# A change to a kernel

A Trainium2 kernel in raw Bass. Each change is traced through the code before it is run; then its result is given, and at the end why.

## The inputs

From the reference program:

~~~python
D_MODEL = 1024
BATCH = 1
SEQ = 1024
DEPTH = 1
DEC_BATCH = 8
DEC_SEQ = 4
PAST_LEN = 4096
PAGE_SIZE = 128
MLA_HEADS = 16
QK_NOPE = 64
QK_ROPE = 32
V_HEAD = 64
Q_LORA = 384
KV_LORA = 256
ROPE_THETA = 10000.0
Q_BLOCK = 128
ATTN_SCALE = (QK_NOPE + QK_ROPE) ** -0.5
SSM_EXPAND = 2
D_INNER = SSM_EXPAND * D_MODEL
SSM_HEADDIM = 64
SSM_HEADS = D_INNER // SSM_HEADDIM
SSM_GROUPS = 4
SSM_STATE = 128
CONV_WIDTH = 4
CONV_DIM = D_INNER + 2 * SSM_GROUPS * SSM_STATE
SSD_CHUNK = 256
D_FF = ((8 * D_MODEL // 3 + 255) // 256) * 256
ALPHA = (2.0 * DEPTH) ** 0.25
BETA = (8.0 * DEPTH) ** -0.25
IN_SPLITS = (Q_LORA, KV_LORA, QK_ROPE, D_INNER, CONV_DIM, SSM_HEADS, 2 * D_MODEL)
IN_OFFSETS = tuple(sum(IN_SPLITS[:i + 1]) for i in range(len(IN_SPLITS) - 1))
D_IN_PROJ = sum(IN_SPLITS)
kernel_name = "hybrid_mla_ssd_gated_deepnorm_step"
~~~

The reference program's inputs, by name, type and shape:

~~~text
x_prompt: float32 [1, 1024, 1024]
x_sample: float32 [8, 4, 1024]
cache_ckv: float32 [1, 320, 128, 256]
cache_kpe: float32 [1, 320, 128, 32]
state_ssm: float32 [1, 8, 32, 64, 128]
state_conv: float32 [1, 8, 3, 3072]
page_table: int32 [8, 32]
w_in: float32 [1, 1024, 7872]
b_gate: float32 [1, 2048]
q_norm_g: float32 [1, 384]
kv_norm_g: float32 [1, 256]
w_uq: float32 [1, 384, 1536]
w_ukv: float32 [1, 256, 2048]
conv_w: float32 [1, 4, 3072]
conv_b: float32 [1, 3072]
dt_bias: float32 [1, 32]
a_log: float32 [1, 32]
d_skip: float32 [1, 32]
ssm_norm_g: float32 [1, 2048]
w_branch_a: float32 [1, 1024, 1024]
w_branch_b: float32 [1, 2048, 1024]
w_out: float32 [1, 1024, 1024]
ln1_g: float32 [1, 1024]
ln1_b: float32 [1, 1024]
w_ffn_gate: float32 [1, 1024, 2816]
w_ffn_up: float32 [1, 1024, 2816]
w_ffn_down: float32 [1, 2816, 1024]
ln2_g: float32 [1, 1024]
ln2_b: float32 [1, 1024]
~~~

## The kernel

This version passes the check below. Parts that the changes do not touch are left out, as marked.

~~~python
from contextlib import ExitStack, contextmanager
import math
import numpy as np
import concourse.bass as bass
from concourse import mybir
F32 = mybir.dt.float32
F32R = mybir.dt.float32r
BF16 = mybir.dt.bfloat16
I32 = mybir.dt.int32
ALU = mybir.AluOpType
ACT = mybir.ActivationFunctionType
AX = mybir.AxisListType.X
P = 128
D_MODEL, SEQ, NB, NT = 1024, 1024, 8, 4
NS = NB * NT
TOK = SEQ + NS
CH = TOK // 3
HEADS, NOPE, ROPE, VH = 16, 64, 32, 64
QH = NOPE + ROPE
QL, KL = 384, 256
PAGE, PAST = 128, 4096
NPG = PAST // PAGE
DI, SH, SP_, SG, SN = 2048, 32, 64, 4, 128
# ... lines 24 to 26 left out
SCALE = QH ** -0.5
KT = D_MODEL // P
C_Q, C_KV, C_PE = 0, QL, QL + KL
# ... lines 30 to 33 left out
UNIT = 1024
RAW, SPLIT = 4, 2
class Tally:
    def __init__(self, sem):
        self.sem, self.n, self.loops = sem, 0, []
# ... lines 39 to 43 left out
    def adds(self, by):
        self.n += by
        return by
    def next(self, by=1):
        self.n += by
        return self.value()
    def same(self):
        return self.value()
    def held(self, by=1):
        self.n += by
        return self.value(by)
# ... lines 55 to 71 left out
TS = 88
LEAD = 6
# ... lines 74 to 86 stand in the diff
    s = np.arange(NS)
    same = (s[:, None] // NT == s[None, :] // NT)
    c["causal_s"] = np.zeros((P, NS))
# ... lines 90 to 105 left out
    parts = [c[n].reshape(P, -1).astype(np.float32) for n in names]
    where, at = {}, 0
# ... lines 108 to 115 left out
def build(nc, a, o, stop=99, debug=None):
    sems = {}
    taken = {"yt_full0": ("x_full0", 48), "yt_full1": ("x_full1", 32), "gt_full0": ("st_full", 48),
             "gt_full1": ("rope_full", 32), "tok_stored": ("x_stored", 32),
             "tok_turned": ("x_turned", 9), "g_hi": ("x_hi", 9), "g_split": ("x_split", 9),
             "affine_ready": ("keys_turned", 9), "scaled": ("keys_out", 9), "centred": ("crow_turned", 6),
# ... lines 122 to 129 stand in the diff
             "weights_turned": ("da_ready", 1), "keys_turned4": ("conv_done0", 12),
# ... lines 131 to 137 stand in the diff
        if name not in sems:
            sems[name] = nc.alloc_semaphore(name)
        return sems[name]
# ... lines 141 to 152 left out
        if debug is not None and name in debug:
# ... lines 154 to 167 left out
    raw = fixed("raw", [P, RAW, UNIT])
    whi = [fixed(f"whi{s}", [P, UNIT], F32R) for s in range(SPLIT)]
    wlo = [fixed(f"wlo{s}", [P, UNIT], F32R) for s in range(SPLIT)]
    table, where, _ = constants()
    cst = fixed("cst", [P, table.shape[1]])
    vecs = fixed("vecs", [P, 96])
    dskip = fixed("dskip", [P, DI // P])
    epsc = fixed("epsc", [P, 4])
    xhi = fixed("xhi", [P, KT, TOK], F32R)
    xlo = fixed("xlo", [P, KT, TOK], F32R)
    floor = fixed.at
    def const(name):
        at, n = where[name]
        return cst[:, at:at + n]
    ident, ones = const("ident"), const("ones")
    V_GATE, V_QN, V_KVN, V_SSM, V_L1G, V_L1B, V_L2G, V_L2B, V_END = 0, 16, 19, 21, 37, 45, 53, 61, 69
    ps = nc.alloc_psum_tensor("ps", [P, 8, 512], F32)
    def out3(b, n=P):
        return ps[0:n, 3 * b:3 * b + 3, 0:CH]
    def thirds(ap):
        return ap.rearrange("p (c n) -> p c n", c=3)
# ... lines 189 to 191 left out
    d_q = scratch("d_q", [HEADS, QH, TOK])
    d_k = scratch("d_k", [HEADS, NOPE, SEQ])
    d_v = scratch("d_v", [HEADS, P, SEQ // P * VH])
    d_kr = scratch("d_kr", [ROPE, TOK])
    d_kvs = scratch("d_kvs", [KL, NS])
# ... lines 197 to 201 left out
    w_in = a["w_in"][0]
# ... lines 203 to 205 left out
    ar = Arena(floor)
# ... lines 207 to 210 left out
    ar = Arena(floor)
    small = ar("small", [P, TOK])
    cq = ar("cq", [P, 3, TOK])
    ckv = ar("ckv", [P, 2, TOK])
    qn_hi, qn_lo = ar("qn_hi", [P, 3, TOK], F32R), ar("qn_lo", [P, 3, TOK], F32R)
    kn_hi, kn_lo = ar("kn_hi", [P, 2, TOK], F32R), ar("kn_lo", [P, 2, TOK], F32R)
    rope_t = ar("rope_t", [P, 2, TOK])
    sq = ar("sq", [P, 2, TOK])
    rs = ar("rs", [P, 2, TOK])
# ... lines 220 to 229 stand in the diff
    HG = SH // SG
    at_conv = floor + 6 * 64 * (-(-TOK * 4 // 64))
    NCONV = CONV // P
    ar = Arena(floor)
# ... lines 234 to 241 left out
    ar = Arena(at_conv)
# ... lines 243 to 263 left out
    ar = Arena(at_z)
# ... lines 265 to 271 left out
    ar = Arena(at_st)
# ... lines 273 to 275 left out
    ar = Arena(at_cw)
# ... lines 277 to 279 left out
    ar = Arena(at_cv)
# ... lines 281 to 283 left out
    ar = Arena(at_so)
    s_new = [ar(f"s_new{b}", [P, 4, P]) for b in range(NEWS)]
    assert ar.at <= at_ccol
    ar = Arena(at_ccol)
    s_xe[1] = ar("s_xe1", [P, HG, SP_])
    assert ar.at <= at_crow
    ar = Arena(at_crow)
# ... lines 291 to 294 left out
    ar = Arena(at_xo)
# ... lines 296 to 298 left out
    ar = Arena(low)
# ... lines 300 to 320 left out
    NBK = NPG // 2
    prb, prt = ar("prb", [P, NBK + 1, P]), ar("prt", [P, NBK + 1, P])
    oseq = ar("oseq", [P, NB, KL])
    ar = Arena(at_kvt)
# ... lines 325 to 327 left out
    ar = Arena(at_kvt)
# ... lines 329 to 331 left out
    ar = Arena(low)
# ... lines 333 to 341 left out
    ar = Arena(at_g)
# ... lines 343 to 347 left out
    ar = Arena(low)
# ... lines 349 to 357 left out
    part, gnorm = ar("part", [P, TOK]), [rsrow, ar("gnorm1", [P, TOK])]
    ar = Arena(low)
# ... lines 360 to 377 left out
    def _(sp):
        k = Counts()
        for name, by in credit.items():
            sp.sem_inc(sem(name), by)
        first = where["ones"][0] + where["ones"][1]
        sp.dma_start(cst[:, 0:first], a["table"][:, 0:first]).then_inc(sem("ident_full"), 16)
        unit = [0]
        def weights(pieces):
            s = unit[0] % RAW
            if unit[0] >= RAW:
                sp.wait_ge(sem("unit_split"), k["unit_split"].next())
            for view, src in pieces:
                sp.dma_start(view(raw[:, s]), src).then_inc(sem(f"raw_full{s}"), k[f"raw_full{s}"].adds(16))
            unit[0] += 1
        def columns(n):
            return lambda r: r.rearrange("p (k n) -> p k n", n=n)
        def tile_of(w, col, n=P):
            return w[:, bass.ds(col, n)].rearrange("(k p) n -> p k n", p=P)
# ... lines 396 to 400 left out
        for name, at, n in (("b_gate", V_GATE, 16), ("q_norm_g", V_QN, 3), ("kv_norm_g", V_KVN, 2),
                            ("ssm_norm_g", V_SSM, 16), ("ln1_g", V_L1G, 8), ("ln1_b", V_L1B, 8),
                            ("ln2_g", V_L2G, 8), ("ln2_b", V_L2B, 8)):
# ... lines 404 to 408 left out
        def small_unit():
            def part(j):
                return lambda r: r.rearrange("p (k n) -> p k n", n=P)[:, :, 32 * j:32 * j + 32]
# ... lines 412 to 424 stand in the diff
                weights([(lambda r: r[:, 0:3 * 2 * QH].rearrange("p (k n) -> p k n", k=3),
                          tile_of(w_uq, (i * 4 + j) * 2 * QH, 2 * QH))])
# ... lines 427 to 431 left out
        sp.wait_ge(sem("unit_done"), 14)
# ... lines 433 to 443 left out
        sp.wait_ge(sem("stored"), 48)
# ... lines 445 to 503 left out
                        sp.wait_ge(sem("stored"), 80)
# ... lines 505 to 513 left out
        sp.wait_ge(sem("unit_done"), 74)
# ... lines 515 to 602 left out
        for i in range(9):
            n = P if i < 8 else NS
            sp.wait_ge(sem("left_read"), k["left_read"].next())
            sp.wait_ge(sem("right_read"), k["right_read"].next())
            dst = o["y_prompt"][0, i * P:i * P + n, :] if i < 8 else o["y_sample"].rearrange("b t d -> (b t) d")
            sp.dma_start(dst, ytok[i][0:n, :]).then_inc(sem("tok_stored"), k["tok_stored"].adds(16))
        sp.wait_ge(sem("tok_stored"), k["tok_stored"].same())
    @block.gpsimd
    def _(pool):
        k = Counts()
        pool.memset(epsc[:, 0:1], 1e-6)
# ... lines 614 to 629 stand in the diff
                with looped(pool, turns, {k["unit_split"]: 4, k["unit_hi"]: 4, k["unit_done"]: 4} |
                            {k[f"raw_full{s}"]: 16 for s in range(RAW)}):
                    for u in range(first, first + RAW):
                        split(u % RAW, u % SPLIT)
            for u in range(end - rest, end):
                split(u % RAW, u % SPLIT)
# ... lines 636 to 650 stand in the diff
            pool.wait_ge(sem("unit_done"), k["unit_done"].next())
            src = raw[:, u % RAW].rearrange("p (k h c n) -> p k h c n", k=2, h=4, n=NOPE)
            hi, lo = (t[s][:, :].rearrange("p (k c h n) -> p k h c n", k=2, h=4, n=NOPE) for t in (whi, wlo))
            for j in range(2):
                last = pool.tensor_tensor(hi[:, j], src[:, j], ones[:, 0:1].unsqueeze(2).unsqueeze(3).broadcast_to([P, 4, 2, NOPE]), ALU.mult)
            last.then_inc(sem("unit_hi"), k["unit_hi"].adds(1))
            pool.wait_ge(sem("unit_hi"), k["unit_hi"].same())
# ... lines 658 to 665 stand in the diff
            split_keys_and_values(u, u % SPLIT)
        split_units(18, UNITS[2] + NCONV + 2)
# ... lines 668 to 729 left out
    def _(pe):
# ... lines 731 to 742 left out
        pe.transpose(ps[:, 6, 0:V_END], rows[:, :], ident[0:V_END, 0:V_END])
        pe.wait_ge(sem("drow_wide"), 1)
# ... lines 745 to 754 stand in the diff
                for c, (at, width) in enumerate(chunks):
                    last = pe.matmul(ps[0:m, 3 * b + c, 0:width], w(j), x[:, j, at:at + width],
# ... lines 757 to 796 stand in the diff
                pe.transpose(ps[0:n, 6 + i % 2, j * P:(j + 1) * P], ckv[:, j, i * P:i * P + n], ident[:, :])
            last = pe.transpose(ps[0:n, 6 + i % 2, KL:KL + ROPE], small[R0:R1, i * P:i * P + n], ident[R0:R1, R0:R1])
            last.then_inc(sem("keys_turned"), k["keys_turned"].adds(1))
        def keys_and_values(s):
# ... lines 801 to 807 stand in the diff
                for t in range(4 * half, 4 * half + 4):
                    if t % 2 == 0 and s:
                        pe.wait_ge(sem("v_read"), k["v_read"].next())
                    for i in range(6):
                        j, part = divmod(i, 3)
                        x, w = ((kn_hi, hi), (kn_lo, hi), (kn_hi, lo))[part]
                        last = pe.matmul(ps[:, VBANK[t // 2], t % 2 * 256:t % 2 * 256 + 256], x[:, j, t * P:(t + 1) * P], w[:, j * 512 + 256:(j + 1) * 512],
                                         start=i == 0, stop=i == 5)
# ... lines 816 to 828 stand in the diff
        pe.wait_ge(sem("keys_out"), k["keys_out"].next(2))
# ... lines 830 to 858 left out
        last = pe.matmul(ps[0:NS, 6, 256:288], const("same_s")[0:NS], da[0:NS, 8], start=True, stop=True)
# ... lines 860 to 867 left out
        last = pe.matmul(ps[0:SH, 7, 0:NS], da[0:NS, 8, :], const("causal_s")[0:NS], start=True, stop=True)
# ... lines 869 to 881 left out
        def third():
# ... lines 883 to 889 left out
                pe.wait_ge(sem("out_free0"), k["out_free0"].next())
            for i in range(3 * KT):
                j, part = divmod(i, 3)
# ... lines 893 to 895 left out
            done = "unit_done" if c == 2 else "third_done"
# ... lines 897 to 902 left out
                pe.wait_ge(sem("bt_read"), k["bt_read"].next())
                pe.wait_ge(sem("cb_read"), k["cb_read"].next())
            else:
                pe.wait_ge(sem("out_free1"), k["out_free1"].next())
# ... lines 907 to 909 left out
            pe.matmul(ps[0:n, BC, P:P + n], s_b[l][:, 0:n], s_c[l][:, 0:n], start=True, stop=True).then_inc(sem("pre_ready"), k["pre_ready"].adds(1))
# ... lines 911 to 917 left out
            pe.matmul(ps[:, PR, :], s_bt[b][:, :], s_xe[b][:, :].rearrange("p h q -> p (h q)"), start=True, stop=True).then_inc(sem("prod_ready"), k["prod_ready"].adds(1))
# ... lines 919 to 1003 left out
        pe.wait_ge(sem("bf_ready"), k["bf_ready"].next(2))
# ... lines 1005 to 1059 left out
        pe.wait_ge(sem("bt_read"), k["bt_read"].next())
        pe.wait_ge(sem("cb_read"), k["cb_read"].next())
# ... lines 1062 to 1087 left out
                last.then_inc(sem("uk_turned"), k["uk_turned"].adds(1))
        pe.wait_ge(sem("uk_ready"), k["uk_ready"].next(8))
# ... lines 1090 to 1092 left out
        last.then_inc(sem("lat_ready"), k["lat_ready"].adds(1))
        def turn_keys(b, i, first=False):
# ... lines 1095 to 1190 left out
        out_free[0] = "res_free"
        def group_sums():
            pe.wait_ge(sem("row_read"), k["row_read"].same())
            pe.wait_ge(sem("squares_added"), k["squares_added"].next())
# ... lines 1195 to 1210 left out
        def group_half(s, b, half, ready=None):
# ... lines 1212 to 1241 left out
        def unit_third(u, c, ready=None):
# ... lines 1243 to 1252 left out
            last.then_inc(sem("unit_done" if c == 2 else "third_ok"), k["unit_done" if c == 2 else "third_ok"].adds(1))
# ... lines 1254 to 1259 left out
            pe.wait_ge(sem("squares_added"), k["squares_added"].next())
# ... lines 1261 to 1292 left out
        def gate_and_up(ready=None):
            for u in range(4):
                dense(u, u % 2, ahi, alo, KT, ready=ready if u == 0 else None)
        def down(v):
            pe.wait_ge(sem("f_split"), k["f_split"].next(2))
            for s in range(2):
                pe.wait_ge(sem("unit_split"), k["unit_split"].next())
                for e in range(4):
                    pe.wait_ge(sem(f"res_free{e % 2}"), k[f"res_free{e % 2}"].next())
                    view = lambda t: lambda j: t[:, j * 512 + e * P:j * 512 + (e + 1) * P]
# ... lines 1303 to 1312 left out
        def last_down(c, e0, e1):
            for e in range(e0, e1):
# ... lines 1315 to 1317 left out
                    pe.wait_ge(sem("part_read"), k["part_read"].next())
                for i in range(6):
                    j, part = divmod(i, 3)
# ... lines 1321 to 1323 left out
                last.then_inc(sem("part_done"), k["part_done"].adds(1))
        thirds_scaled = [0]
        def by_token(i):
            n = P if i < 8 else NS
            if i == 0:
                pe.wait_ge(sem("part_read"), k["part_read"].next(6))
            if i >= 3:
                pe.wait_ge(sem("left_read"), k["left_read"].next())
                pe.wait_ge(sem("right_read"), k["right_read"].next())
            while thirds_scaled[0] * CH < i * P + n:
                pe.wait_ge(sem("affine_ready"), k["affine_ready"].next(KT))
# ... lines 1335 to 1358 left out
    def _(act):
        k = Counts()
        def x_hi(b, at, n):
            act.wait_ge(sem("x_turned"), k["x_turned"].next())
            src = ps[:, 2 * b:2 * b + 2, :].rearrange("p a n -> p (a n)")[:, 0:KT * n].rearrange("p (j n) -> p j n", n=n)
            act.activation(xhi[:, :, bass.ds(at, n)], src, ACT.Copy).then_inc(sem("x_hi"), k["x_hi"].adds(1))
        for t in range(8):
            x_hi(t % 2, t * P, P)
        x_hi(0, SEQ, NS)
# ... lines 1368 to 1394 stand in the diff
            act.wait_ge(sem("keys_out"), k["keys_out"].next())
# ... lines 1396 to 1420 stand in the diff
        act.wait_ge(sem("keys_turned"), k["keys_turned"].next(9))
        for s in range(4):
            for half, b in enumerate((0, 1)):
# ... lines 1424 to 1426 left out
                act.activation(kvh[b], src, ACT.Copy).then_inc(sem(f"out_free{b}"), k[f"out_free{b}"].adds(1))
                act.wait_ge(sem(f"out_free{b}"), k[f"out_free{b}"].same())
# ... lines 1429 to 1439 left out
        def conv_out(n):
            b, tile = n % 2, (n + DI // P) % NCONV
            act.wait_ge(sem("unit_done"), k["unit_done"].next())
            act.activation(thirds(xraw[b][:, CW - 1:]), out3(b), ACT.Copy).then_inc(sem(f"out_free{b}"), k[f"out_free{b}"].adds(1))
# ... lines 1444 to 1448 left out
        def x_out(half):
            act.wait_ge(sem("x_whole"), k["x_whole"].next(4))
            act.dma_start(d_x[half * 4 * P:(half + 1) * 4 * P].rearrange("(j p) n -> p j n", p=P), xo[:, :, :]).then_inc(sem("x_stored"), k["x_stored"].adds(16))
# ... lines 1452 to 1481 left out
        def third_out():
            u, c = divmod(thirds_done[0], 3)
            thirds_done[0] += 1
            done = "unit_done" if c == 2 else "third_done"
# ... lines 1486 to 1488 left out
            func, bias = (ACT.Silu, 0.0) if u < 16 else (ACT.Sigmoid, vecs[:, V_GATE + u - 16:V_GATE + u - 15])
            act.activation(zo[u % 2][:, c * CH:(c + 1) * CH], ps[:, c, 0:CH], func, bias=bias).then_inc(sem(f"third_free{c}"), k[f"third_free{c}"].adds(1))
            if c == 2:
                for i in range(3):
                    act.wait_ge(sem(f"third_free{i}"), k[f"third_free{i}"].same())
                dst = d_z[u * P:(u + 1) * P, :] if u < 16 else d_g[(u - 16) * P:(u - 15) * P, :]
# ... lines 1495 to 1500 left out
            act.wait_ge(sem("pre_ready"), k["pre_ready"].next())
            act.activation(s_bt[b][0:n, :], ps[0:n, 4, 0:P], ACT.Copy).then_inc(sem("bt_read"), k["bt_read"].adds(1))
# ... lines 1503 to 1546 left out
        act.wait_ge(sem("stored"), k["stored"].same())
# ... lines 1548 to 1607 left out
            act.wait_ge(sem("uk_turned"), k["uk_turned"].next())
            act.activation(ukt[:, 2 * i:2 * i + 2, :].rearrange("p h c -> p (h c)"), ps[0:NOPE, i, :], ACT.Copy).then_inc(sem("uk_ready"), k["uk_ready"].adds(1))
        act.wait_ge(sem("lat_ready"), k["lat_ready"].next())
        for j in range(2):
            act.activation(qall[:, :, j, :].rearrange("p b (h t) -> p b h t", t=NT),
                                               ps[:, j, :].rearrange("p (h b t) -> p b h t", h=HEADS, t=NT), ACT.Copy).then_inc(sem("qlat_ready"), k["qlat_ready"].adds(1))
# ... lines 1614 to 1645 left out
            act.dma_start(d_att[:, SEQ:TOK].rearrange("(j p) n -> p j n", p=P), oats[:, :, :]).then_inc(sem("stored"), k["stored"].adds(16))
            act.wait_ge(sem("stored"), k["stored"].same())
# ... lines 1648 to 1667 left out
        done = UNITS[6]
# ... lines 1669 to 1671 left out
            act.wait_ge(sem("unit_done"), done + 12 + 4 * g)
# ... lines 1673 to 1679 left out
                act.wait_ge(sem("unit_done"), done + 20 + e)
# ... lines 1681 to 1693 left out
        def root_of(c):
            act.wait_ge(sem("sums_done"), k["sums_done"].next())
            n = CH // TS
            act.activation(stat[0:TS, c * n:(c + 1) * n], ps[0:TS, 7, CH:CH + n], ACT.Sqrt, bias=epsc[0:TS, 1:2],
                           scale=1.0 / D_MODEL).then_inc(sem("rooted"), k["rooted"].adds(1))
# ... lines 1699 to 1721 left out
            act.wait_ge(sem("unit_done"), k["unit_done"].next())
            act.activation(thirds(fg[j]), out3(0), ACT.Silu).then_inc(sem("res_free0"), k["res_free0"].adds(1))
            act.wait_ge(sem("unit_done"), k["unit_done"].next())
# ... lines 1725 to 1743 left out
            act.activation(ytok[i][0:n, 0:512], ps[0:n, 2 * (i % 3), :], ACT.Copy).then_inc(sem("left_read"), k["left_read"].adds(1))
# ... lines 1745 to 1765 left out
    def _(dve):
        k = Counts()
        def x_lo(b, at, n):
            dve.wait_ge(sem("x_hi"), k["x_hi"].next())
            src = ps[:, 2 * b:2 * b + 2, :].rearrange("p a n -> p (a n)")[:, 0:KT * n].rearrange("p (j n) -> p j n", n=n)
            dve.tensor_tensor(xlo[:, :, bass.ds(at, n)], src,
                                               xhi[:, :, bass.ds(at, n)].bitcast(F32), ALU.subtract).then_inc(sem("x_split"), k["x_split"].adds(1))
# ... lines 1773 to 1776 left out
        dve.tensor_copy(drow2[:, :].rearrange("p (a b) -> p a b", a=2),
                        drow[:, :].unsqueeze(2).broadcast_to([16, 2, 64])).then_inc(sem("drow_wide"), 1)
        dve.wait_ge(sem("vecs_turned"), 1)
# ... lines 1780 to 1792 stand in the diff
                dve.tensor_tensor(lo[:, j], t[:, j], hi[:, j].bitcast(F32), ALU.subtract).then_inc(sem(f"{name}_split"), k[f"{name}_split"].adds(1))
        def square(to, src):
            dve.tensor_tensor(sq[:, to], src, src, ALU.mult).then_inc(step.sem, step.adds(1))
            dve.wait_ge(step.sem, step.same())
        def add_squares(to, last):
            name = "sq_ready" if last else "dve_step"
# ... lines 1799 to 1842 stand in the diff
            dve.wait_ge(sem(f"keys_stored{i % 2}"), k[f"keys_stored{i % 2}"].held(32))
# ... lines 1844 to 1855 stand in the diff
            k[f"out_free{b}"].n = SET_USES
        for s in range(4):
            for name in (("q_stored0", "q_stored1") if s == 0 else ("keys_stored0", "keys_stored1") if s == 1 else (f"v_stored{s % 2}",)):
                dve.wait_ge(sem(name), k[name].same() if s < 2 else 32)
            for v, bank in enumerate(VBANK):
                if v < 3:
                    dve.wait_ge(sem("v_turned"), k["v_turned"].next())
                else:
                    dve.wait_ge(sem("unit_done"), 14 + s + 1)
# ... lines 1865 to 1872 left out
            dve.memset(xraw[b][:, 0:CW - 1], 0.0).then_inc(sem("dve_step"), k["dve_step"].adds(1))
        dve.wait_ge(sem("cw_ready"), k["cw_ready"].same())
        dve.wait_ge(sem("dve_step"), k["dve_step"].same())
        def conv_tile(n):
# ... lines 1877 to 1879 left out
            dve.wait_ge(sem(f"out_free{b}"), k[f"out_free{b}"].next())
            dve.wait_ge(sem(f"cv_free{b}"), k[f"cv_free{b}"].held())
            dve.tensor_copy(xs7[b][:, :, 0:3], cw[:, t, 5:29].rearrange("p (s t) -> p s t", t=3)).then_inc(step.sem, step.adds(1))
            dve.tensor_copy(xs7[b][:, :, 3:7], xraw[b][:, 3 + SEQ:].rearrange("p (s t) -> p s t", t=NT)).then_inc(step.sem, step.adds(1))
            dve.tensor_copy(ccol[:, t, 0:3], xraw[b][:, SEQ:SEQ + 3]).then_inc(step.sem, step.adds(1))
            dve.tensor_scalar(cv[b][:, 0:SEQ], xraw[b][:, 0:SEQ], tap(0), tap(4), ALU.mult, ALU.add).then_inc(sem("conv_a"), k["conv_a"].adds(1))
            dve.wait_ge(step.sem, step.same())
            dve.tensor_copy(ccol[:, t, 3:27].rearrange("p (s t) -> p s t", t=3), xs7[b][:, :, 4:7]).then_inc(step.sem, step.adds(1))
            dve.tensor_scalar(sample, xs7[b][:, :, 0:NT], tap(0), tap(4), ALU.mult, ALU.add).then_inc(sem("conv_a"), k["conv_a"].adds(1))
# ... lines 1889 to 1964 left out
            dve.wait_ge(sem("pre_ready"), k["pre_ready"].next())
            xt = ps[0:n, 3, :].rearrange("p (h q) -> p h q", q=SP_)
            dve.tensor_tensor(s_xd[b][0:n], xt, wide(dt_, SP_), ALU.mult).then_inc(sem("xd_ready"), k["xd_ready"].adds(1))
            dve.wait_ge(sem("bt_read"), k["bt_read"].next())
# ... lines 1969 to 1976 left out
            dve.wait_ge(sem("cb_read"), k["cb_read"].same())
# ... lines 1978 to 1992 left out
            dve.wait_ge(sem("prod_ready"), k["prod_ready"].next())
# ... lines 1994 to 2005 left out
                dve.wait_ge(sem("stored"), 80)
# ... lines 2007 to 2047 left out
        dve.wait_ge(sem("unit_done"), 74)
        dve.tensor_copy(ident_b[:, :], ident).then_inc(sem("bf_ready"), k["bf_ready"].adds(1))
        dve.tensor_copy(after_b[:, :], const("after")).then_inc(sem("bf_ready"), k["bf_ready"].adds(1))
# ... lines 2051 to 2118 left out
        dve.wait_ge(sem("qlat_ready"), k["qlat_ready"].next(2))
# ... lines 2120 to 2188 left out
            dve.tensor_tensor(sq4[0], sq4[0], sq4[2], ALU.add).then_inc(sem("squares_added"), k["squares_added"].adds(1))
# ... lines 2190 to 2318 left out
        def add_squares(n):
            for h in (4, 2, 1):
                dve.wait_ge(sem("squared") if h == 4 else step.sem, k["squared"].next(2) if h == 4 else step.same())
                total = k["squares_added"] if h == 1 else step
                dve.tensor_tensor(sqb[n][:, 0:h, :], sqb[n][:, 0:h, :], sqb[n][:, h:2 * h, :], ALU.add).then_inc(total.sem, total.adds(1))
# ... lines 2324 to 2453 left out
~~~

## The check

Each version is built for the chip and then run in the instruction-level simulator with its race detector on. The run must end, and the outputs must be finite and agree with the reference within bounds. A version can fail by a data race, a semaphore race, a deadlock, NaN or inf, wrong values, a read of memory that it has not written, or a refusal by the build. The simulator fills memory that was never written with NaN and refuses most reads of bytes that still belong to an earlier tile.

## Change 1, to the kernel above

~~~diff
--- before.py
+++ after.py
@@ -74,13 +74,12 @@
 UNITS = {1: 6, 2: 18, 3: 74, 4: 74, 5: 74, 6: 74}
 TOTAL_UNITS = 74 + 6 * 4 + 8 + 6 * (FF // 256)
 def constants():
-    half = ROPE // 2
     inv = (np.float32(10000.0) ** (-np.arange(0, ROPE, 2, dtype=np.float32) / np.float32(ROPE))).astype(np.float32)
     pos = np.concatenate([np.arange(SEQ), np.tile(PAST + np.arange(NT), NB)]).astype(np.float32)
     ang = (inv[:, None] * pos[None, :]).astype(np.float32)
     rope = np.zeros((2, P, TOK), np.float32)
-    rope[0, NOPE:QH] = np.tile(np.cos(ang), (2, 1))
-    rope[1, QH:QH + half], rope[1, QH + half:P] = -np.sin(ang), np.sin(ang)
+    rope[0, 0:QH] = np.tile(np.cos(ang), (6, 1))
+    rope[1, NOPE:P] = np.tile(np.concatenate([-np.sin(ang), np.sin(ang)]), (2, 1))
     c = {"ident": np.eye(P), "ones": np.ones((P, P))}
     at = np.arange(P)
     c["causal"] = (at[:, None] <= at[None, :]) * 1.0
@@ -122,8 +121,8 @@
              "mean_ready": ("crow_ready", 6), "srow_ready": ("kn_split", 2), "yg_ready": ("qn_split", 3),
              "f_hi": ("cw_ready", 2), "f_split": ("st_turned", 2), "ssq_ready": ("sq_ready", 2), "ssq_used": ("sq_used", 2),
              "res_half": ("x_whole", 8), "res_free0": ("half_done", 8), "res_free1": ("key_turned", 1),
-             "yt_free0": ("qn_normed", 3), "yt_free1": ("kn_normed", 2), "gt_free0": ("q_turned", 16),
-             "gt_free1": ("v_turned", 12), "step_full2": ("keys_stored0", 192), "step_full3": ("keys_stored1", 160), "third_done": ("q_stored0", 144),
+             "yt_free0": ("qn_normed", 3), "yt_free1": ("kn_normed", 2), "gt_free0": ("q_turned", 8),
+             "gt_free1": ("v_turned", 12), "step_full2": ("keys_stored0", 192), "step_full3": ("keys_stored1", 160), "third_done": ("q_stored0", 272),
              "si_full2": ("k_stored0", 80), "si_full3": ("k_stored1", 80),
              "new_stored2": ("v_stored0", 48), "new_stored3": ("v_stored1", 48), "state_read": ("kn_hi", 2), "xe_ready": ("drow_wide", 1), "xd_ready": ("vecs_turned", 1),
              "pads_ready": ("prep_read", 3), "new_ready": ("sums_ready", 1), "kv_used": ("dt_turned", 1),
@@ -131,7 +130,8 @@
              "inv_ready": ("e_ready", 32), "n_ready": ("dm_ready", 36),
              "third_ok": ("sub_done", 8), "mu_ready": ("act_turned", 2), "squared": ("v_read", 16), "sums_done": ("act_ready", 3),
              "rooted": ("rows_ready", 1), "inverted": ("rate_ready", 1), "row_ready": ("abs_ready", 1), "row_read": ("u_exp", 1),
-             "part_done": ("pre_ready", 36), "part_read": ("cb_read", 36), "squares_added": ("bf_ready", 2), "left_read": ("bt_read", 36), "right_read": ("prod_ready", 32)}
+             "part_done": ("pre_ready", 36), "part_read": ("cb_read", 36), "squares_added": ("bf_ready", 2), "left_read": ("bt_read", 36), "uk_turned": ("norm_rooted", 2), "uk_ready": ("norm_inverted", 2), "lat_ready": ("norm_row", 6),
+             "qlat_ready": ("norm_read", 6), "right_read": ("prod_ready", 32)}
     def sem(name):
         if name in taken:
             return sem(taken[name][0])
@@ -220,10 +220,11 @@
     tokst = [sq[:, b, 0:KL + ROPE] for b in range(2)]
     qh = [cq[:, 0], cq[:, 1]]
     kvh = [ckv[:, b, 0:SEQ] for b in range(2)]
-    rot = [rs[:, 0], ar("rot1", [P, TOK])]
+    rot, qr = rs[:, 1], [rs[:, 0], ar("qr1", [P, TOK])]
+    nstat, ninv = ar("nstat", [P, TOK // TS]), ar("ninv", [P, TOK // TS])
     vst = [t.rearrange("p a n -> p (a n)")[:, 0:4 * 512].rearrange("p (h a n) -> p h a n", h=4, n=VH) for t in (cq[:, 0:2], sq[:, :])]
     R2 = P
-    SET_USES = 24
+    SET_USES = 15
     VBANK = (2, 6, 5, 7)
     R0, R1 = NOPE, QH
     low = floor - 2 * 64 * (-(-KT * TOK * 4 // 64))
@@ -412,13 +413,13 @@
             weights([(part(0), tile_of(w_in, C_DT, 32)), (part(1), tile_of(w_in, C_DT, 32)),
                      (part(2), tile_of(w_in, C_PE, 32))] +
                     [(lambda r, h=h: part(3)(r)[:, :, 16 * h:16 * h + 16], tile_of(w_in, C_PE + 16 * (1 - h), 16)) for h in range(2)])
-        small_unit()
+        for j in range(2):
+            weights([(columns(P), tile_of(w_in, C_KV + j * P))])
         for j in range(3):
             weights([(columns(P), tile_of(w_in, C_Q + j * P))])
+        small_unit()
         sp.dma_start(cst[:, first:], a["table"][:, first:]).then_inc(sem("cst_full"), 16)
-        for j in range(2):
-            weights([(columns(P), tile_of(w_in, C_KV + j * P))])
-        for j, (r0, r1) in enumerate(((R0, R1), (R1, R2))):
+        for j, (r0, r1) in enumerate(((0, R1), (R0, R2))):
             sp.dma_start(rope_t[r0:r1, j, :], a["rope"][j, r0:r1, :]).then_inc(sem("rope_full"), k["rope_full"].adds(16))
         with looped(sp, 2, {k["unit_split"]: 4} | {k[f"raw_full{s}"]: 16 for s in range(RAW)}) as i:
             for j in range(4):
@@ -614,16 +615,16 @@
         pool.memset(epsc[:, 2:3], 1e-6 / SCALE ** 2)
         pool.memset(epsc[:, 1:2], 1e-5).then_inc(sem("eps_ready"), 1)
         pool.wait_ge(sem("ident_full"), 16)
-        def split(u, s, first=False):
-            pool.wait_ge(sem(f"raw_full{u}"), k[f"raw_full{u}"].next(16 * (5 if first else 1)))
+        def split(u, s, pieces=1):
+            pool.wait_ge(sem(f"raw_full{u}"), k[f"raw_full{u}"].next(16 * pieces))
             if k["unit_split"].n >= SPLIT or k["unit_split"].loops:
                 pool.wait_ge(sem("unit_done"), k["unit_done"].next())
             pool.tensor_tensor(whi[s][:, :], raw[:, u], ones[:, 0:1].broadcast_to([P, UNIT]), ALU.mult).then_inc(sem("unit_hi"), k["unit_hi"].adds(1))
             pool.wait_ge(sem("unit_hi"), k["unit_hi"].same())
             pool.tensor_tensor(wlo[s][:, :], raw[:, u], whi[s][:, :].bitcast(F32), ALU.subtract).then_inc(sem("unit_split"), k["unit_split"].adds(1))
-        split(0, 0, True)
-        for u in range(1, 4):
+        for u in range(5):
             split(u % RAW, u % SPLIT)
+        split(5 % RAW, 5 % SPLIT, 5)
         def split_units(first, end):
             turns, rest = divmod(end - first, RAW)
             if turns:
@@ -636,15 +637,18 @@
         def split_queries(u, s):
             pool.wait_ge(sem(f"raw_full{u % RAW}"), k[f"raw_full{u % RAW}"].next(16))
             pool.wait_ge(sem("unit_done"), k["unit_done"].next())
-            src = raw[:, u % RAW, 0:6 * QH].rearrange("p (a n) -> p a n", n=QH)
-            hi, lo = (t[s][:, 0:6 * P].rearrange("p (a n) -> p a n", n=P) for t in (whi, wlo))
-            parts = ((slice(0, QH), slice(0, QH)), (slice(QH, QH + 16), slice(NOPE + 16, QH)), (slice(QH + 16, P), slice(NOPE, NOPE + 16)))
-            for dst, at in parts:
-                last = pool.tensor_tensor(hi[:, :, dst], src[:, :, at], ones[:, 0:1].unsqueeze(2).broadcast_to([P, 6, at.stop - at.start]), ALU.mult)
+            src = raw[:, u % RAW, 0:6 * QH].rearrange("p (k h n) -> p k h n", k=3, n=QH)
+            def part(t, at, n):
+                return t[s][:, 0:6 * P].rearrange("p (k n) -> p k n", k=3)[:, :, at:at + 2 * n].rearrange("p k (h n) -> p k h n", h=2)
+            parts = ((0, NOPE, slice(0, NOPE), slice(0, NOPE)), (P, ROPE, slice(0, ROPE), slice(NOPE, QH)),
+                     (P + 2 * ROPE, ROPE, slice(0, 16), slice(NOPE + 16, QH)), (P + 2 * ROPE, ROPE, slice(16, ROPE), slice(NOPE, NOPE + 16)))
+            for first, n, dst, at in parts:
+                last = pool.tensor_tensor(part(whi, first, n)[:, :, :, dst], src[:, :, :, at],
+                                          ones[:, 0:1].unsqueeze(2).unsqueeze(3).broadcast_to([P, 3, 2, at.stop - at.start]), ALU.mult)
             last.then_inc(sem("unit_hi"), k["unit_hi"].adds(1))
             pool.wait_ge(sem("unit_hi"), k["unit_hi"].same())
-            for dst, at in parts:
-                last = pool.tensor_tensor(lo[:, :, dst], src[:, :, at], hi[:, :, dst].bitcast(F32), ALU.subtract)
+            for first, n, dst, at in parts:
+                last = pool.tensor_tensor(part(wlo, first, n)[:, :, :, dst], src[:, :, :, at], part(whi, first, n)[:, :, :, dst].bitcast(F32), ALU.subtract)
             last.then_inc(sem("unit_split"), k["unit_split"].adds(1))
         def split_keys_and_values(u, s):
             pool.wait_ge(sem(f"raw_full{u % RAW}"), k[f"raw_full{u % RAW}"].next(16))
@@ -658,8 +662,6 @@
             for j in range(2):
                 last = pool.tensor_tensor(lo[:, j], src[:, j], hi[:, j].bitcast(F32), ALU.subtract)
             last.then_inc(sem("unit_split"), k["unit_split"].adds(1))
-        for u in range(4, 6):
-            split(u % RAW, u % SPLIT)
         for u in range(6, 14):
             split_queries(u, u % SPLIT)
         for u in range(14, 18):
@@ -745,10 +747,12 @@
         pe.transpose(ps[:, 6, 128:144], drow2[:, :], ident[0:16, 0:16]).then_inc(sem("vecs_turned"), 1)
         pe.wait_ge(sem("x_split"), k["x_split"].next(2))
         out_free = ["out_free"]
-        def products(b, hi, lo, xh, xl, kt, chunks, m=P, ready=None):
+        def products(b, hi, lo, xh, xl, kt, chunks, m=P, ready=None, between={}):
             n = 3 * kt
             for i in range(n):
                 j, part = i // 3, i % 3
+                if i in between:
+                    between[i]()
                 if ready and part == 0:
                     pe.wait_ge(sem(ready(j)), k[ready(j)].next())
                 w, x = ((hi, xh), (hi, xl), (lo, xh))[part]
@@ -757,40 +761,57 @@
                                      start=i == 0, stop=i == n - 1)
             return last
         all_tokens = [(c * CH, CH) for c in range(3)]
-        def dense(u, b, xh, xl, kt, wait_free=True, ready=None):
+        def dense(u, b, xh, xl, kt, wait_free=True, ready=None, between={}):
             pe.wait_ge(sem("unit_split"), k["unit_split"].next())
             if wait_free:
                 pe.wait_ge(sem(f"{out_free[0]}{b}"), k[f"{out_free[0]}{b}"].next())
             s = u % SPLIT
             view = lambda t: lambda j: t[:, j * P:(j + 1) * P]
-            products(b, view(whi[s]), view(wlo[s]), xh, xl, kt, all_tokens, ready=ready).then_inc(sem("unit_done"), k["unit_done"].adds(1))
-        owed, uses = {}, [0]
-        def bank_set(releases):
+            products(b, view(whi[s]), view(wlo[s]), xh, xl, kt, all_tokens, ready=ready, between=between).then_inc(sem("unit_done"), k["unit_done"].adds(1))
+        uses = [0]
+        def bank_set():
             b = uses[0] % 2
-            if b in owed:
-                pe.wait_ge(sem(f"out_free{b}"), k[f"out_free{b}"].next(owed[b]))
-            owed[b] = releases
+            if uses[0] >= 2:
+                pe.wait_ge(sem(f"out_free{b}"), k[f"out_free{b}"].next())
             uses[0] += 1
             return b
-        def sum_rows(i):
-            b = bank_set(1)
+        def norm_sums(i):
             pe.wait_ge(sem("sq_ready"), k["sq_ready"].next())
-            for c, (at, width) in enumerate(all_tokens):
-                last = pe.matmul(ps[:, 3 * b + c, 0:width], ones, sq[:, i, at:at + width], start=True, stop=True)
+            if i:
+                pe.wait_ge(sem("norm_read"), k["norm_read"].next(2))
+            for t in range(TOK // TS):
+                last = pe.matmul(ps[0:TS, 6, CH + t:CH + t + 1], sq[:, 0, t * TS:(t + 1) * TS], ones[:, 0:1], start=True, stop=True)
             last.then_inc(sem("sq_used"), k["sq_used"].adds(1))
+        def norm_rows(c):
+            if c == 0:
+                pe.wait_ge(sem("norm_inverted"), k["norm_inverted"].next())
+            if c == 2:
+                pe.wait_ge(sem("norm_read"), k["norm_read"].next())
+            for t in range(CH // TS):
+                at = c * (CH // TS) + t
+                last = pe.matmul(ps[:, 7 - c % 2, t * TS:(t + 1) * TS], ninv[0:TS, at:at + 1].broadcast_to([TS, P]), ident[0:TS, 0:TS],
+                                 start=True, stop=True)
+            last.then_inc(sem("norm_row"), k["norm_row"].adds(1))
+        def first_rows():
+            norm_rows(0)
+            norm_rows(1)
+        def norm_between(i):
+            return {8: lambda: norm_sums(i), 12: first_rows, 16: lambda: norm_rows(2)}
         def query_pair(p):
             pe.wait_ge(sem("unit_split"), k["unit_split"].next())
-            for h in range(2):
-                b = bank_set(2)
-                view = lambda t: lambda j: t[:, (j * 2 + h) * P:(j * 2 + h + 1) * P]
+            for part, at in enumerate((P, 0)):
+                b = bank_set()
+                view = lambda t: lambda j: t[:, j * 2 * P + at:j * 2 * P + at + P]
                 last = products(b, view(whi[p % 2]), view(wlo[p % 2]), qn_hi, qn_lo, 3, all_tokens,
-                                ready=(lambda j: "qn_split") if p == h == 0 else None)
-                last.then_inc(sem("half_done" if h == 0 else "unit_done"), k["half_done" if h == 0 else "unit_done"].adds(1))
+                                ready=(lambda j: "qn_split") if p == part == 0 else None)
+                done = "unit_done" if part else "half_done"
+                last.then_inc(sem(done), k[done].adds(1))
         def key_tile(i):
             n = P if i < 8 else NS
             if i == 0:
                 pe.wait_ge(sem("kn_normed"), k["kn_normed"].next(2))
                 pe.wait_ge(sem("key_turned"), k["key_turned"].next(1))
+                pe.wait_ge(sem("norm_read"), k["norm_read"].next(2))
             if i >= 2:
                 pe.wait_ge(sem("keys_out"), k["keys_out"].next())
             for j in range(2):
@@ -801,7 +822,7 @@
             pe.wait_ge(sem("unit_split"), k["unit_split"].next())
             hi, lo = whi[s % 2], wlo[s % 2]
             for half in range(2):
-                b = bank_set(1)
+                b = bank_set()
                 view = lambda t: lambda j: t[:, j * 512 + half * P:j * 512 + (half + 1) * P]
                 last = products(b, view(hi), view(lo), kn_hi, kn_lo, 2, [(0, 512), (512, 512)])
                 last.then_inc(sem("sub_done"), k["sub_done"].adds(1))
@@ -816,13 +837,9 @@
                     if t % 2:
                         last.then_inc(sem("v_turned" if t < 7 else "unit_done"), k["v_turned" if t < 7 else "unit_done"].adds(1))
         for u in range(6):
-            if u == 5:
-                sum_rows(0)
-            dense(u, bank_set(1), xhi, xlo, KT, wait_free=False)
+            dense(u, bank_set(), xhi, xlo, KT, wait_free=False, between=norm_between(u // 3) if u in (2, 5) else {})
         for p in range(8):
             query_pair(p)
-            if p == 0:
-                sum_rows(1)
             for i in range(2 * (p - 3), min(2 * (p - 3) + 2, 9)) if p >= 3 else ():
                 key_tile(i)
         pe.wait_ge(sem("kn_split"), k["kn_split"].next(2))
@@ -1368,27 +1385,26 @@
         def small_tile(b, to):
             act.wait_ge(sem("unit_done"), k["unit_done"].next())
             act.activation(thirds(to), out3(b), ACT.Copy).then_inc(sem(f"out_free{b}"), k[f"out_free{b}"].adds(1))
-        def norm_root(j, n):
+        def norm_root(i, n):
             act.wait_ge(sem("sq_used"), k["sq_used"].next())
-            act.activation(thirds(rs[:, j]), out3(1), ACT.Sqrt, bias=epsc[:, 0:1] if j else epsc[:, 2:3],
-                           scale=1.0 / n if j else 1.0 / (n * SCALE ** 2)).then_inc(sem("out_free1"), k["out_free1"].adds(1))
+            act.activation(nstat[0:TS, :], ps[0:TS, 6, CH:CH + TOK // TS], ACT.Sqrt, bias=epsc[0:TS, 2 * i:2 * i + 1],
+                           scale=1.0 / (n * SCALE ** 2) if i else 1.0 / n).then_inc(sem("norm_rooted"), k["norm_rooted"].adds(1))
         def upper(name, t, hi, n):
             for j in range(n):
                 act.wait_ge(sem(f"{name}_normed"), k[f"{name}_normed"].next())
                 act.activation(hi[:, j], t[:, j], ACT.Copy).then_inc(sem(f"{name}_hi"), k[f"{name}_hi"].adds(1))
-        def head_sets(p):
-            return (1, 0) if p == 0 else (0, 1)
         def query_pair(p):
-            for h, b in enumerate(head_sets(p)):
-                done = "half_done" if h == 0 else "unit_done"
-                act.wait_ge(sem(done), k[done].next())
-                act.wait_ge(sem(f"q_stored{b}"), k[f"q_stored{b}"].same())
-                act.activation(thirds(qh[b][0:NOPE]), out3(b, NOPE), ACT.Copy).then_inc(sem(f"out_free{b}"), k[f"out_free{b}"].adds(1))
-                k[f"out_free{b}"].n += 1
-            for h, b in enumerate(head_sets(p)):
-                act.wait_ge(sem("q_turned"), k["q_turned"].next())
-                act.wait_ge(sem(f"out_free{b}"), k[f"out_free{b}"].same())
-                act.dma_start(d_q[2 * p + h], qh[b][0:QH]).then_inc(sem(f"q_stored{b}"), k[f"q_stored{b}"].adds(16))
+            b = p % 2
+            act.wait_ge(sem("unit_done"), k["unit_done"].next())
+            act.wait_ge(sem(f"q_stored{b}"), k[f"q_stored{b}"].same())
+            act.activation(thirds(qh[b]), out3(1), ACT.Copy).then_inc(sem("out_free1"), k["out_free1"].adds(1))
+            k["out_free0"].n += 1
+            act.wait_ge(sem("q_turned"), k["q_turned"].next())
+            for h in range(2):
+                act.dma_start(d_q[2 * p + h, NOPE:QH], qr[b][ROPE * h:ROPE * h + ROPE]).then_inc(sem(f"q_stored{b}"), k[f"q_stored{b}"].adds(16))
+            act.wait_ge(sem("out_free1"), k["out_free1"].same())
+            for h in range(2):
+                act.dma_start(d_q[2 * p + h, 0:NOPE], qh[b][NOPE * h:NOPE * h + NOPE]).then_inc(sem(f"q_stored{b}"), k[f"q_stored{b}"].adds(16))
         def key_tile(i):
             n = P if i < 8 else NS
             to = (o_ckv[0][i * P:i * P + n, :], o_kpe[0][i * P:i * P + n, :]) if i < 8 else (o_ckv[1], o_kpe[1])
@@ -1396,25 +1412,25 @@
             for part, dst in zip((tokst[i % 2][0:n, 0:KL], tokst[i % 2][0:n, KL:KL + ROPE]), to):
                 act.dma_start(dst, part).then_inc(sem(f"keys_stored{i % 2}"), k[f"keys_stored{i % 2}"].adds(16))
         act.wait_ge(sem("vecs_ready"), 2)
-        small_tile(0, small[:, :])
-        act.wait_ge(sem("out_free0"), k["out_free0"].same())
+        small_tile(0, ckv[:, 0])
+        small_tile(1, ckv[:, 1])
+        norm_root(0, KL)
+        small_tile(0, cq[:, 0])
+        upper("kn", ckv, kn_hi, 2)
+        act.dma_start(d_kvs.rearrange("(k p) n -> p k n", p=P), ckv[:, :, SEQ:TOK]).then_inc(sem("stored"), k["stored"].adds(16))
+        small_tile(1, cq[:, 1])
+        small_tile(0, cq[:, 2])
+        norm_root(1, QL)
+        upper("qn", cq, qn_hi, 3)
+        small_tile(1, small[:, :])
+        act.wait_ge(sem("out_free1"), k["out_free1"].same())
         act.dma_start(d_small, small[0:SH, :]).then_inc(sem("stored"), k["stored"].adds(16))
-        for u, to in enumerate((cq[:, 0], cq[:, 1], cq[:, 2], ckv[:, 0])):
-            small_tile((u + 1) % 2, to)
-        norm_root(0, QL)
-        upper("qn", cq, qn_hi, 3)
-        small_tile(0, ckv[:, 1])
-        act.wait_ge(sem("key_turned"), k["key_turned"].next())
-        act.dma_start(d_kr, small[R0:R1, :]).then_inc(sem("stored"), k["stored"].adds(16))
         act.wait_ge(sem("qn_split"), k["qn_split"].next(3))
         for p in range(8):
             query_pair(p)
             if p == 0:
-                norm_root(1, KL)
-            elif p == 1:
-                upper("kn", ckv, kn_hi, 2)
-                act.wait_ge(sem("kn_normed"), k["kn_normed"].same())
-                act.dma_start(d_kvs.rearrange("(k p) n -> p k n", p=P), ckv[:, :, SEQ:TOK]).then_inc(sem("stored"), k["stored"].adds(16))
+                act.wait_ge(sem("key_turned"), k["key_turned"].next())
+                act.dma_start(d_kr, small[R0:R1, :]).then_inc(sem("stored"), k["stored"].adds(16))
             for i in range(2 * (p - 3), min(2 * (p - 3) + 2, 9)) if p >= 3 else ():
                 key_tile(i)
         act.wait_ge(sem("kn_split"), k["kn_split"].next(2))
@@ -1780,13 +1796,20 @@
         dve.tensor_copy(vecs[:, 0:V_END], ps[:, 6, 0:V_END]).then_inc(sem("vecs_ready"), 1)
         dve.tensor_copy(dskip[:, :], ps[:, 6, 128:144]).then_inc(sem("vecs_ready"), 1)
         step = k["dve_step"]
-        def norm(name, b, by, r, t, n, g):
-            dve.wait_ge(sem(f"out_free{b}"), by)
-            dve.reciprocal(rs[:, r], rs[:, r]).then_inc(step.sem, step.adds(1))
-            dve.wait_ge(step.sem, step.same())
-            for j in range(n):
-                dve.scalar_tensor_tensor(out=t[:, j], in0=t[:, j], scalar=vecs[:, g + j:g + j + 1], in1=rs[:, r],
-                                         op0=ALU.mult, op1=ALU.mult).then_inc(sem(f"{name}_normed"), k[f"{name}_normed"].adds(1))
+        def norm(name, t, n, g):
+            dve.wait_ge(sem("norm_rooted"), k["norm_rooted"].next())
+            dve.reciprocal(ninv[0:TS, :], nstat[0:TS, :]).then_inc(sem("norm_inverted"), k["norm_inverted"].adds(1))
+            for c in range(3):
+                at = slice(c * CH, (c + 1) * CH)
+                dve.wait_ge(sem("norm_row"), k["norm_row"].next())
+                for j in range(n):
+                    last = dve.scalar_tensor_tensor(out=t[:, j, at], in0=t[:, j, at], scalar=vecs[:, g + j:g + j + 1], in1=ps[:, 7 - c % 2, 0:CH],
+                                                    op0=ALU.mult, op1=ALU.mult)
+                    if c == 2 and j < n - 1:
+                        last.then_inc(sem(f"{name}_normed"), k[f"{name}_normed"].adds(1))
+                last.then_inc(sem("norm_read"), k["norm_read"].adds(1))
+            dve.wait_ge(sem("norm_read"), k["norm_read"].same())
+            dve.nop().then_inc(sem(f"{name}_normed"), k[f"{name}_normed"].adds(1))
         def lower(name, t, lo, hi, n):
             for j in range(n):
                 dve.wait_ge(sem(f"{name}_hi"), k[f"{name}_hi"].next())
@@ -1799,44 +1822,44 @@
             dve.tensor_tensor(sq[:, to], sq[:, to], sq[:, 1 - to], ALU.add).then_inc(sem(name), k[name].adds(1))
             if not last:
                 dve.wait_ge(step.sem, step.same())
+        dve.wait_ge(sem("out_free0"), 1)
+        square(0, ckv[:, 0])
         dve.wait_ge(sem("out_free1"), 1)
+        square(1, ckv[:, 1])
+        add_squares(0, True)
+        norm("kn", ckv, 2, V_KVN)
+        dve.wait_ge(sem("out_free0"), 2)
+        dve.wait_ge(sem("sq_used"), k["sq_used"].next())
         square(0, cq[:, 0])
-        dve.wait_ge(sem("out_free0"), 2)
+        lower("kn", ckv, kn_lo, kn_hi, 2)
+        dve.wait_ge(sem("out_free1"), 2)
         square(1, cq[:, 1])
         add_squares(0, False)
-        dve.wait_ge(sem("out_free1"), 2)
+        dve.wait_ge(sem("out_free0"), 3)
         square(1, cq[:, 2])
         add_squares(0, True)
-        dve.wait_ge(sem("sq_ready"), k["sq_ready"].same())
-        dve.wait_ge(sem("vecs_ready"), 2)
-        norm("qn", 1, 3, 0, cq, 3, V_QN)
+        norm("qn", cq, 3, V_QN)
         lower("qn", cq, qn_lo, qn_hi, 3)
-        dve.wait_ge(sem("rope_full"), k["rope_full"].next(32))
-        dve.wait_ge(sem("qn_split"), k["qn_split"].same())
-        dve.tensor_tensor(rot[0][R0:R1], small[R1:R2, :], rope_t[R1:R2, 1], ALU.mult).then_inc(step.sem, step.adds(1))
-        dve.tensor_tensor(small[R0:R1, :], small[R0:R1, :], rope_t[R0:R1, 0], ALU.mult).then_inc(step.sem, step.adds(1))
-        dve.wait_ge(step.sem, step.same())
-        dve.tensor_tensor(small[R0:R1, :], small[R0:R1, :], rot[0][R0:R1], ALU.add).then_inc(sem("key_turned"), k["key_turned"].adds(1))
-        dve.wait_ge(sem("out_free0"), 3)
-        square(1, ckv[:, 0])
-        dve.wait_ge(sem("out_free0"), 4)
-        dve.wait_ge(sem("sq_used"), k["sq_used"].next())
-        square(0, ckv[:, 1])
-        add_squares(1, True)
         def rotate(p):
-            for h, b in enumerate((1, 0) if p == 0 else (0, 1)):
-                done = "half_done" if h == 0 else "unit_done"
-                dve.wait_ge(sem(done), p + 1 if h == 0 else 6 + p + 1)
-                dve.wait_ge(sem(f"q_stored{b}"), k[f"q_stored{b}"].held(16))
-                dve.tensor_tensor(thirds(rot[b][R0:R1]), ps[R1:R2, 3 * b:3 * b + 3, 0:CH], thirds(rope_t[R1:R2, 1]), ALU.mult).then_inc(step.sem, step.adds(1))
-                dve.tensor_tensor(thirds(qh[b][R0:R1]), ps[R0:R1, 3 * b:3 * b + 3, 0:CH], thirds(rope_t[R0:R1, 0]),
-                                  ALU.mult).then_inc(sem(f"out_free{b}"), k[f"out_free{b}"].adds(1))
-                k[f"out_free{b}"].n = 0
-                dve.wait_ge(step.sem, step.same())
-                dve.wait_ge(sem(f"out_free{b}"), turned_by(p, b))
-                dve.tensor_tensor(qh[b][R0:R1], qh[b][R0:R1], rot[b][R0:R1], ALU.add).then_inc(sem("q_turned"), k["q_turned"].adds(1))
-        def turned_by(p, b):
-            return 4 + 2 * (p + 1) if b == 0 else 3 + 2 * (p + 1) + (p > 0)
+            to = qr[p % 2][0:NOPE]
+            dve.wait_ge(sem("half_done"), p + 1)
+            dve.wait_ge(sem(f"q_stored{p % 2}"), k[f"q_stored{p % 2}"].held(64))
+            if p:
+                dve.wait_ge(sem("q_turned"), k["q_turned"].same())
+            if p == 1:
+                dve.wait_ge(sem("key_turned"), k["key_turned"].same())
+            dve.tensor_tensor(thirds(rot[0:NOPE]), ps[NOPE:P, 0:3, 0:CH], thirds(rope_t[NOPE:P, 1]), ALU.mult).then_inc(step.sem, step.adds(1))
+            dve.tensor_tensor(thirds(to), ps[0:NOPE, 0:3, 0:CH], thirds(rope_t[0:NOPE, 0]), ALU.mult).then_inc(sem("out_free0"), 1)
+            dve.wait_ge(step.sem, step.same())
+            dve.wait_ge(sem("out_free0"), 3 + p + 1)
+            dve.tensor_tensor(to, to, rot[0:NOPE], ALU.add).then_inc(sem("q_turned"), k["q_turned"].adds(1))
+        def turn_key():
+            dve.wait_ge(sem("out_free1"), 3)
+            dve.wait_ge(sem("q_turned"), k["q_turned"].same())
+            dve.tensor_tensor(rot[R0:R1], small[R1:R2, :], rope_t[R1:R2, 1], ALU.mult).then_inc(step.sem, step.adds(1))
+            dve.tensor_tensor(small[R0:R1, :], small[R0:R1, :], rope_t[R0:R1, 0], ALU.mult).then_inc(step.sem, step.adds(1))
+            dve.wait_ge(step.sem, step.same())
+            dve.tensor_tensor(small[R0:R1, :], small[R0:R1, :], rot[R0:R1], ALU.add).then_inc(sem("key_turned"), k["key_turned"].adds(1))
         def key_tile(i):
             n = P if i < 8 else NS
             dve.wait_ge(sem("keys_turned"), k["keys_turned"].next())
@@ -1844,12 +1867,11 @@
             if i == 0:
                 dve.wait_ge(sem("sq_used"), k["sq_used"].next())
             dve.tensor_copy(tokst[i % 2][0:n], ps[0:n, 6 + i % 2, 0:KL + ROPE]).then_inc(sem("keys_out"), k["keys_out"].adds(1))
+        dve.wait_ge(sem("rope_full"), k["rope_full"].next(32))
         for p in range(8):
             rotate(p)
-            if p == 1:
-                norm("kn", 1, 6, 1, ckv, 2, V_KVN)
-            elif p == 2:
-                lower("kn", ckv, kn_lo, kn_hi, 2)
+            if p == 0:
+                turn_key()
             for i in range(2 * (p - 3), min(2 * (p - 3) + 2, 9)) if p >= 3 else ():
                 key_tile(i)
         for b in range(2):
~~~

### Trace

1. Hunks in order.
- `constants`: `rope[0, 0:QH]` holds cosines, `rope[1, NOPE:P]` holds sines for two heads.
- `taken`: bases `q_turned` 8, `q_stored0` 272; four new names `norm_rooted` 2, `norm_inverted` 2, `norm_row` 6, `norm_read` 6.
- Buffers: one `rot`, `qr[0..1]`, `nstat`, `ninv`; `SET_USES` 15.
- SP: order kv0, kv1, q0..q2, small; larger `rope_t` loads.
- Pool: small unit (5 pieces) at unit 5; new query column layout.
- PE: `between` callbacks, one release per bank set, norm sums in bank 6, norm rows in banks 7 and 6.
- PE units: callbacks in units 2 and 5, `sum_rows` gone.
- ACT: `norm_root` on [88,12], `query_pair` copies only nope rows, four DMAs per pair.
- DVE: `norm` reads PSUM rows; `rotate` once per pair; `turn_key` after pair 0.

2. RoPE table. `np.tile(np.cos(ang), (6, 1))` is 16*6 = 96 rows, equal to `0:QH`. The sine block is 32 rows tiled twice, 64 rows, equal to `NOPE:P`. Loads are `(0, R1)` and `(R0, R2)`, covering rows 0..95 of table 0 and 64..127 of table 1. `turn_key` reads rows 64..95 of table 0 and 96..127 of table 1, where row 96 starts the second -sin/sin block. Correct.

3. Pool and raw slots. Units 0..4 use one piece in slots 0,1,2,3,0; unit 5 is slot 1. SP adds 80 to `raw_full1` for it, and `split(5 % RAW, 5 % SPLIT, 5)` takes `next(80)`. SP issues unit 4 after `unit_split` 1, which Pool reaches from raw data alone. The later `cst` load therefore waits for no `unit_done` of PE.

4. Query layout. Within each k block of 256 columns: nope 0..127, rope 128..191, swapped 192..255. All 768 columns are written. PE's first part reads `at = P`, so PSUM rows 0..63 are rope of both heads and 64..127 the swapped halves; the second part gives nope. Swapped columns 0..15 take source NOPE+16.., multiplied by -sin: x1*cos - x2*sin. Columns 16..31 take x1 times sin. The patterns are [P,3,2,n], with as many dims as the key split's [P,4,2,64].

5. Norm arithmetic. Matmul with `sq[:, 0, t*TS:(t+1)*TS]` against `ones[:, 0:1]` puts token sums on partitions 0..87, column CH+t; 12 columns, 352..363, fit the 512-column bank. `norm_rows` contracts broadcast `ninv` with the identity, giving ninv[n] in column n for every partition. `norm_root(0, KL)` uses `epsc` 0 and 1/n; `norm_root(1, QL)` uses `epsc` 2 and 1/(n*SCALE**2), so the scale stays with the queries.

6. Can the pauses inside a dense unit deadlock? Unit 2, i=8: PE needs `sq_ready` 1. DVE supplies it from `ckv` tiles after `out_free0` 1 and `out_free1` 1, given by ACT for units 0 and 1. PE raises `sq_used`; ACT's next item is `norm_root(0)`, ahead of its wait for unit 2. DVE inverts, PE at i=12 writes rows 0 and 1, DVE reads row 0 and raises `norm_read` 1, PE at i=16 passes. Unit 5: ACT has finished `upper("kn")`, `cq` 1 and 2; DVE has `sq_ready` 2 after `out_free0` 3. ACT then runs `norm_root(1)` before waiting on unit 5. PE waits for `norm_read` 3 and then 4; DVE supplies 4 from its c=0. No cycle.

7. Bank conflicts. Row 1 writes bank 6 only after `norm_inverted`, which follows ACT's read. Row 2 writes bank 7 after DVE's first row read. `norm_sums(1)` waits for 3, all earlier reads done. `key_tile(0)` takes `next(2)`: 1+2+1+2 = 6, the last read. The initial vector reads of bank 6 precede ACT's `vecs_ready` 2, hence `out_free0`, hence `sq_ready`. The open accumulation group is in banks 0-2 or 3-5; the Trainium skill's "PSUM — Partial Sum Buffer" page says `first_mm` clears bits only in its own bank, so the group survives.

8. Removed waits. DVE no longer waits on `vecs_ready` before using `vecs` as scalars. ACT waits for 2 before its first `small_tile`, and DVE waits `out_free0` 1, so the order stands. The dropped `sq_ready` self-wait is replaced for the next writer of `sq[:, 0]` by `sq_used`. Squares wait on `step` before `norm` overwrites `ckv` or `cq`.

9. `norm` signals. At c=2, j < n-1 operations raise `*_normed`; the last raises `norm_read`. The final `dve.nop()` is a sequencer-only increment, which the PSUM page warns is not a completion signal. Here `dve.wait_ge(sem("norm_read"), k["norm_read"].same())` stands before it, so the last write has completed. The first j's signal covers its c=0,1 slices by VectorE's strict FIFO queue. Totals are 2 and 3, matching the `taken` bases. The second `nstat` write follows `sq_used` 2, itself after `norm_read` 3; the second `ninv` write follows DVE's own `norm_row` 3 wait. Both are safe.

10. Bank set counts. Uses are 6 + 16 + 8 = 30, 15 per set. Queries start at use 6, so rope is set 0 and nope set 1, as DVE and ACT read them. DVE's wait is 3+p+1: 4 at p=0, 11 at p=7. ACT's `out_free1` is 3+p+1. ACT reaches 15 on both; PE waited 14 times, so its next is 15. `SET_USES` 15 agrees. The key/value phase begins at use 22, set 0, as ACT's `(0, 1)` expects.

11. Query stores. Each pair adds 4*16 = 64 on `q_stored{p%2}`; four pairs give 256. The old base 144 was 128 plus 16, and 272 is 256 plus the same 16, suggesting a starting credit whose lines are left out. `held(64)` then waits for all prior stores before `qr` is overwritten; ACT's `same()` guards `qh`. ACT's rope DMAs follow `q_turned`, nope DMAs follow its `out_free1`. DVE waits both totals before `vst` reuses `cq`.

12. `rot` reuse. Pair p waits for `q_turned` p, and pair 1 also for `key_turned`. `rotate` reads PSUM and `rope_t` both at partition 64 and writes at 0; the sum has both SBUF inputs at 0. In `turn_key`, the inputs share starts 96, then 64, 64. VectorE's quadrant warning is not met.

13. Small and key stores. Small is unit 5 in set 1; ACT waits `out_free1` 3 before `d_small`, rows 0..31, disjoint from rows 64..95 that DVE rotates. `d_kr` waits `key_turned`. `d_kvs` follows both `kn_normed` and reads columns 1024..1055, outside `kvh`. `stored` still reaches 48.

14. Space. `qr1` replaces `rot1` at equal size; the two statistics take 48 bytes each. Growth is small and the complete total cannot be formed. The later arenas' overlap with `qr1`, now read by DMA, is guarded where printed by the `q_stored` waits; SP's lines after `unit_done` 14 are left out.

15. Forecast: no fault found. The riskiest new access is the bank 6/7 sharing between norm rows and key tiles, closed by `pe.wait_ge(sem("norm_read"), k["norm_read"].next(2))` in `key_tile`. Remaining doubt is in left-out reuse of `qr` bytes and hidden consumers of `q_stored`. A pass is expected.

Verdict before the run: it passes the check (chance of passing: 82 in 100).

### Result

The version passed the check. It also gave the right result on a Trainium2 chip.

## Why change 1 passed

A near version failed with a data race:

~~~text
RaceCondition: Single-core race (core 0)
WRITE(rs_76) without proper synchronization with prior op READ(rs_76) which is DVE instruction #51, but this WRITE is only synchronized with DVE instructions through #50.
Prior Instruction I-17829 : DVE TensorTensor wait:S[out_free0]>=5 out=[dt.float32@qr1_77_set:[[1056, 64], [1, 1056]]] in=[dt.float32@qr1_77_set:[[1056, 64], [1, 1056]], dt.float32@rs_76_set+1056:[[2112, 64], [1, 1056]]] op=AluOpType.add  update:S[q_turned]++1
[cut]
~~~

From that version to this one:

~~~diff
--- before.py
+++ after.py
@@ -1845,4 +1845,8 @@
             dve.wait_ge(sem("half_done"), p + 1)
             dve.wait_ge(sem(f"q_stored{p % 2}"), k[f"q_stored{p % 2}"].held(64))
+            if p:
+                dve.wait_ge(sem("q_turned"), k["q_turned"].same())
+            if p == 1:
+                dve.wait_ge(sem("key_turned"), k["key_turned"].same())
             dve.tensor_tensor(thirds(rot[0:NOPE]), ps[NOPE:P, 0:3, 0:CH], thirds(rope_t[NOPE:P, 1]), ALU.mult).then_inc(step.sem, step.adds(1))
             dve.tensor_tensor(thirds(to), ps[0:NOPE, 0:3, 0:CH], thirds(rope_t[0:NOPE, 0]), ALU.mult).then_inc(sem("out_free0"), 1)
@@ -1852,4 +1856,5 @@
         def turn_key():
             dve.wait_ge(sem("out_free1"), 3)
+            dve.wait_ge(sem("q_turned"), k["q_turned"].same())
             dve.tensor_tensor(rot[R0:R1], small[R1:R2, :], rope_t[R1:R2, 1], ALU.mult).then_inc(step.sem, step.adds(1))
             dve.tensor_tensor(small[R0:R1, :], small[R0:R1, :], rope_t[R0:R1, 0], ALU.mult).then_inc(step.sem, step.adds(1))
~~~

`rot` is one buffer, `rs[:, 1]`, rewritten by every pair. The near version's message names the reader: `wait:S[out_free0]>=5` equals `3 + p + 1` at p = 1, `out` is `qr1`, and the input `rs_76_set+1056` over 64 partitions is `rot[0:NOPE]`. That is pair 1's final add, DVE #51. The unnamed write is likely pair 2's first multiply, `dve.tensor_tensor(thirds(rot[0:NOPE]), ...)`. DVE was synchronised only through #50, likely the multiply that raises `out_free0`; no wait covered the add itself.

In the passing version `if p:` leads to `dve.wait_ge(sem("q_turned"), k["q_turned"].same())`. The add carries the `q_turned` increment, so pair 2 waits for 2 and its write follows the read. Pair 1 was likely spared in the near version because `turn_key` runs between: its wait on `step` covers later DVE instructions than pair 0's add, and its own use of `rot` is on rows 64 to 95, away from rows 0 to 63.

The Trainium skill's VectorE page measures the hazard for read-after-write. The near version on a chip: not run.

The trace in hindsight. Step 12 decided the hazard that the near version exposed: "Pair p waits for `q_turned` p". At p = 2 that is 2, the increment on pair 1's add. The step did not single this out; the closing step ranked the bank 6/7 sharing as riskiest, and those waits recount correctly as 1, 3, 4 and 6. The 30 bank uses, 15 per set, and the 256 added to each `q_stored` also hold. Step 11's starting credit of 16 was inferred from left-out lines, and step 14 could not form the space total or see SP's lines after `unit_done` 14. The pass settles for this build that the kernel fits and that no race was reported on the reused bytes.

To carry over. When two scratch buffers used in turn become one that every iteration rewrites, check that a wait that covers the last reader (on its own increment or on a later one that implies it), or an explicit drain, stands before the next write, even when both run on the same VectorE queue; a wait on the instruction just before that reader does not cover it.
